# A change to a kernel

A Trainium2 kernel in Tile for eight cores. Each change is traced through the code before it is run; then its result is given, and at the end why.

## The inputs

From the reference program:

~~~python
D_MODEL = 1024
BATCH = 1
SEQ = 1024
DEPTH = 1
GRID_W = 64
HG_HEADS = 4
HG_DK = 128
HG_DV = 128
HG_W = HG_HEADS * HG_DK
HG_CHUNK = 64
AT_HEADS = 8
AT_KV_HEADS = 2
AT_GROUP = AT_HEADS // AT_KV_HEADS
AT_HD = 64
AT_W = AT_HEADS * AT_HD
AT_KV_W = AT_KV_HEADS * AT_HD
Q_BLOCK = 128
ROPE_THETA = 10000.0
ROPE_AXIS_DIM = AT_HD // 2
D_FF = 2816
CONV_W = 3
EPS = 1e-6
IN_SIZES = (HG_W, HG_W, HG_W, HG_W, HG_W,
            AT_W, AT_KV_W, AT_KV_W,
            D_MODEL, D_MODEL)
D_IN = int(sum(IN_SIZES))
IN_SPLITS = tuple(int(v) for v in np.cumsum(IN_SIZES)[:-1])
kernel_name = "hybrid_hgrn2_gqa2drope_convffn_encoder"
_first_inputs = setup_float32
_narrow_inputs = setup_float32
~~~

The reference program's inputs, by name, type and shape, before any split over the cores:

~~~text
x: bfloat16 [1, 1024, 1024]
norm1_g: bfloat16 [1, 1024]
w_in: bfloat16 [1, 1024, 5376]
hg_lb_fwd: bfloat16 [2, 512]
hg_lb_bwd: bfloat16 [2, 512]
hg_onorm_g: bfloat16 [1, 128]
q_norm_g: bfloat16 [1, 64]
k_norm_g: bfloat16 [1, 64]
w_branch_a: bfloat16 [1, 512, 1024]
w_branch_b: bfloat16 [1, 512, 1024]
w_out: bfloat16 [1, 1024, 1024]
norm2_g: bfloat16 [1, 1024]
w_up: bfloat16 [1, 1024, 5632]
conv_w: bfloat16 [1, 3, 5632]
conv_b: bfloat16 [1, 5632]
w_down: bfloat16 [1, 2816, 1024]
~~~

## The kernel

This version passes the check below.

~~~python
from contextlib import ExitStack
from itertools import cycle
import ml_dtypes
import numpy as np
import concourse.bass as bass
from concourse import mybir
from concourse.replica_groups import get_cc_xor_peer_info
BF = mybir.dt.bfloat16
FH = mybir.dt.float16
F32 = mybir.dt.float32
U8 = mybir.dt.uint8
AF = mybir.ActivationFunctionType
OP = mybir.AluOpType
AX = mybir.AxisListType
EPS = 1e-6
GROUPS = [list(range(8))]
def input_shard_spec():
    return {}
def _tables():
    bf = ml_dtypes.bfloat16
    eye = np.eye(128, dtype=np.float32)
    perm = np.stack([eye, eye[::-1]]).astype(bf)
    pos = np.arange(1024)
    inv = 10000.0 ** (-np.arange(0, 32, 2, dtype=np.float32) / 32.0)
    trig = []
    for d in range(2):
        t = pos if d == 0 else 1023 - pos
        cols = []
        for p in (t // 64, t % 64):
            ang = p.astype(np.float32)[:, None] * inv[None, :]
            cols.append((np.cos(ang), np.sin(ang)))
        cos, sin = (np.concatenate([cols[0][j], cols[1][j]], axis=1) for j in range(2))
        cs = np.stack([cos, sin], axis=1)
        trig.append(cs.reshape(8, 128, 64).transpose(1, 0, 2).reshape(128, 512))
    trig = np.stack(trig).astype(np.float16)
    hm = np.ones((8, 130), np.float32)
    hm[0, 0] = 0
    hm[7, 129] = 0
    core = np.concatenate([hm, (np.arange(8) % 2)[:, None].astype(np.float32)], axis=1).astype(bf)
    p = np.arange(128)
    amask = ((p[:, None] <= p[None, :]) & (p[:, None] // 64 == p[None, :] // 64)).astype(np.uint8)
    return perm, trig, core, amask
def kernel(tc, ins, outs):
    nc = tc.nc
    out = outs[0]
    pid = nc.partition_id()
    dirv = pid % 2
    head = pid // 2
    kvh = pid // 4
    perm_np, trig_np, core_np, amask_np = _tables()
    perm_d = nc.inline_tensor(perm_np, "c_perm")
    trig_d = nc.inline_tensor(trig_np, "c_trig")
    core_d = nc.inline_tensor(core_np, "c_core")
    amask_d = nc.inline_tensor(amask_np, "c_amask")
    x = ins["x"][0]
    w_in = ins["w_in"][0]
    w_up = ins["w_up"][0]
    w_down = ins["w_down"][0]
    V, S, G, T, Y = nc.vector, nc.scalar, nc.gpsimd, nc.tensor, nc.sync
    with ExitStack() as es:
        P = es.enter_context(tc.sbuf_pool(name="P", bufs=1))
        W = es.enter_context(tc.sbuf_pool(name="W", bufs=10))
        PS = es.enter_context(tc.psum_pool(name="PS", bufs=1))
        NB = {"s1": 2, "s2": 2, "pv": 1, "b1": 2, "gx": 1}
        def bank(shape, name="pb", tag="b1"):
            return PS.tile(shape, F32, name=name, tag=tag, bufs=NB[tag])
        esA = ExitStack()
        A = esA.enter_context(tc.sbuf_pool(name="A", bufs=1))
        esX = ExitStack()
        X = esX.enter_context(tc.sbuf_pool(name="X", bufs=1))
        perm = P.tile([128, 128], BF, name="perm")
        ident = P.tile([128, 128], BF, name="ident")
        G.dma_start(out=perm[:], in_=perm_d[bass.ds(dirv, 1), :, :].rearrange("a p f -> p (a f)"))
        nident = P.tile([128, 128], BF, name="nident")
        xall = X.tile([128, 8, 1024], BF, name="xall")
        xt = [xall[:, i, :] for i in range(8)]
        mypos = (dirv * (15 - 2 * pid) + pid) % 8
        win = X.tile([128, 8, 576], BF, name="win")
        def xload(i):
            Y.dma_start(out=xt[i][:], in_=x[bass.ds((dirv * (7 - 2 * i) + i) * 128, 128), :])
        def wcols(dst0, off, n):
            Y.dma_start(out=win[:, :, dst0:dst0 + n],
                        in_=w_in[:, bass.ds(off, n)].rearrange("(k p) c -> p k c", p=128))
        for i in range(4):
            xload(i)
        wcols(0, 1024 + dirv * 512 + head * 128, 128)
        wcols(256, 2560 + pid * 64, 64)
        wcols(320, 3072 + kvh * 64, 64)
        wcols(384, 512 + head * 128, 128)
        wcols(512, 3200 + kvh * 64, 64)
        xload(4)
        xload(5)
        xh = X.tile([2, 1024], BF, name="xh")
        Y.dma_start(out=xh[0:1, :], in_=x[bass.ds((pid * 128 + 1023) % 1024, 1), :])
        Y.dma_start(out=xh[1:2, :], in_=x[bass.ds((pid * 128 + 128) % 1024, 1), :])
        wcols(128, head * 128, 128)
        xload(6)
        xload(7)
        vrow = P.tile([128, 3, 128], BF, name="vrow")
        V.memset(vrow[0:32, 0, :], 0.0)
        epsc = P.tile([128, 1], F32, name="epsc")
        V.memset(epsc[:], EPS)
        S.preload_act_table_set("natural_log_exp_and_others")
        S.dma_start(out=vrow[0:8, 0, :], in_=ins["norm1_g"][0].rearrange("(r f) -> r f", f=128))
        S.dma_start(out=ident[:], in_=perm_d[0])
        G.dma_start(out=vrow[16:18, 0, :], in_=ins["hg_lb_fwd"][:, bass.ds(head * 128, 128)])
        G.dma_start(out=vrow[18:20, 0, :], in_=ins["hg_lb_bwd"][:, bass.ds(head * 128, 128)])
        G.dma_start(out=vrow[20:21, 0, :], in_=ins["hg_onorm_g"][:, :])
        G.dma_start(out=vrow[8:16, 0, :], in_=ins["norm2_g"][0].rearrange("(r f) -> r f", f=128))
        gqk = P.tile([128, 2, 64], BF, name="gqk")
        G.dma_start(out=gqk[:, 0, :], in_=ins["q_norm_g"][0:1, :].to_broadcast([128, 64]))
        G.dma_start(out=gqk[:, 1, :], in_=ins["k_norm_g"][0:1, :].to_broadcast([128, 64]))
        trig = A.tile([128, 8, 2, 32], FH, name="trig")
        G.dma_start(out=trig[:], in_=trig_d[bass.ds(dirv, 1), :, :].rearrange("a p (t c d) -> p (a t) c d", t=8, c=2))
        corec = P.tile([128, 131], BF, name="corec")
        G.dma_start(out=corec[:], in_=core_d[bass.ds(pid, 1), :].to_broadcast([128, 131]))
        amask = P.tile([128, 128], U8, name="amask")
        G.dma_start(out=amask[:], in_=amask_d[:, :])
        G.dma_start(out=vrow[0:44, 1, :], in_=ins["conv_w"][0, 0].rearrange("(r f) -> r f", f=128))
        G.dma_start(out=vrow[44:88, 1, :], in_=ins["conv_w"][0, 1].rearrange("(r f) -> r f", f=128))
        G.dma_start(out=vrow[0:44, 2, :], in_=ins["conv_w"][0, 2].rearrange("(r f) -> r f", f=128))
        G.dma_start(out=vrow[44:88, 2, :], in_=ins["conv_b"][0].rearrange("(r f) -> r f", f=128))
        def wtile():
            return W.tile([128, 4096], BF, name="wt", tag="wt")
        gp = []
        for i in range(5):
            t = wtile()
            tv = t[:].rearrange("p (k c) -> p k c", k=8)
            c0 = (2048, 4352, 4864, 3328, 3840)[i]
            Y.dma_start(out=tv, in_=w_in[:, c0:c0 + 512].rearrange("(k p) c -> p k c", p=128))
            gp.append(tv)
        wa = wtile()[:].rearrange("p (k c) -> p k c", k=4)
        Y.dma_start(out=wa, in_=ins["w_branch_a"][0].rearrange("(k p) c -> p k c", p=128))
        wb = wtile()[:].rearrange("p (k c) -> p k c", k=4)
        Y.dma_start(out=wb, in_=ins["w_branch_b"][0].rearrange("(k p) c -> p k c", p=128))
        wo = []
        for o in range(2):
            t = wtile()[:].rearrange("p (k c) -> p k c", k=4)
            Y.dma_start(out=t, in_=ins["w_out"][0][o * 512:(o + 1) * 512, :].rearrange("(k p) c -> p k c", p=128))
            wo.append(t)
        wu, wd = [None] * 11, [None] * 6
        def load_up(i, t, mid=None):
            t = t.rearrange("p (k g c) -> p k g c", k=8, g=2)
            for g in range(2):
                if g and mid:
                    mid()
                c0 = g * 2816 + i * 256
                Y.dma_start(out=t[:, :, g, :], in_=w_up[:, c0:c0 + 256].rearrange("(k p) c -> p k c", p=128))
            wu[i] = t
        def load_down(i, t):
            n = 4 if i < 5 else 2
            t = t.rearrange("p (k c) -> p k c", k=4)
            Y.dma_start(out=t[:, 0:n], in_=w_down[i * 512:i * 512 + n * 128, :].rearrange("(k p) c -> p k c", p=128))
            wd[i] = t
        ffn_order = []
        for i in range(6):
            ffn_order += [(load_up, 2 * i)] + ([(load_up, 2 * i + 1)] if i < 5 else []) + [(load_down, i)]
        onesm = P.tile([128, 128], BF, name="onesm")
        G.memset(onesm[:], 1.0 / 1024)
        onesh = P.tile([128, 128], BF, name="onesh")
        G.memset(onesh[:], 1.0 / 128)
        rmask = A.tile([128, 1024], BF, name="rmask")
        G.memset(rmask[:], 1.0)
        G.memset(rmask[:].rearrange("p (n c) -> p n c", c=64)[:, :, 0:1], 0.0)
        def rsqrt(dst, src, scale=1.0):
            S.activation(dst, src, AF.Ln, scale=scale, bias=epsc[:])
            S.activation(dst, dst, AF.Exp, scale=-0.5)
        uT = P.tile([128, 8, 1024], FH, name="uT", tag="uT")
        stat = A.tile([128, 16], F32, name="stat")
        permr = A.tile([128, 8, 128], FH, name="permr")
        vec = P.tile([128, 24], F32, name="vec")
        g1c, g2c, onc = vec[:, 0:8], vec[:, 8:16], vec[:, 20:21]
        corf = P.tile([128, 131], F32, name="corf")
        hmask, dflag = corf[:, 0:130], corf[:, 130:131]
        lbd = P.tile([128, 8], F32, name="lbd")
        lb, omlb, nomlb = lbd[:, 4:5], lbd[:, 5:6], lbd[:, 6:7]
        sg = A.tile([128, 1024], F32, name="sg", tag="sg")
        qh = A.tile([128, 1024], BF, name="qh")
        tok = A.tile([128, 8, 384], FH, name="tok")
        G.memset(tok[:, :, 320:384], 1.0)
        def sq_act(i):
            jk = A.tile([128, 1024], BF, name="jka", tag="ep")
            S.activation(jk[:], xt[i][:], AF.Square, scale=1.0 / 32, accum_out=stat[:, i:i + 1])
        def sq_dve(i):
            jk = A.tile([128, 1024], BF, name="jkv", tag="en")
            V.scalar_tensor_tensor(out=jk[:], in0=xt[i][:], scalar=1.0 / 1024, in1=xt[i][:],
                                   op0=OP.mult, op1=OP.mult, accum_out=stat[:, i:i + 1])
        def rs(p):
            i = p * 2
            rsqrt(stat[:, 8 + i:10 + i], stat[:, i:i + 2])
            for ii in (i, i + 1):
                V.tensor_scalar(out=permr[:, ii, :], in0=perm[:], scalar1=stat[:, 8 + ii:9 + ii], scalar2=None, op0=OP.mult)
        def tr(p, mid=None):
            for k2 in range(4):
                pt = bank([128, 2, 256], "tps", "s1" if k2 % 2 else "s2")
                for kk_ in range(2):
                    k = k2 * 2 + kk_
                    for q in range(2):
                        T.matmul(pt[:, kk_, q * 128:(q + 1) * 128], lhsT=xt[p * 2 + q][:, k * 128:(k + 1) * 128],
                                 rhs=permr[:, p * 2 + q, :], start=True, stop=True)
                for kk_ in range(2):
                    k = k2 * 2 + kk_
                    dst = uT[:, k, p * 256:(p + 1) * 256]
                    if k2 % 2 == 0:
                        S.activation(dst, pt[:, kk_, :], AF.Copy, scale=g1c[:, k:k + 1])
                    else:
                        V.tensor_scalar(out=dst, in0=pt[:, kk_, :], scalar1=g1c[:, k:k + 1], scalar2=None, op0=OP.mult)
                if k2 == 1 and mid:
                    mid()
        def tokproj(i):
            pp = bank([128, 320], "pp")
            for k in range(8):
                T.matmul(pp[:], lhsT=uT[:, k, i * 128:(i + 1) * 128], rhs=win[:, k, 256:576], start=(k == 0), stop=(k == 7))
            S.activation(tok[:, i, 0:320], pp[:], AF.Copy)
        def projp(pf, p, w0):
            for k in range(8):
                T.matmul(pf[:, (p % 2) * 256:(p % 2 + 1) * 256], lhsT=win[:, k, w0:w0 + 128], rhs=uT[:, k, p * 256:(p + 1) * 256],
                         start=(k == 0), stop=(k == 7))
        def sigmoid_exp(dst, src, tmp, scale=-1.0):
            S.activation(tmp, src, AF.Exp, scale=scale)
            S.activation(tmp, tmp, AF.Ln, bias=1.0)
            S.activation(dst, tmp, AF.Exp, scale=-1.0)
        gl = A.tile([128, 1024], F32, name="gl")
        xT = P.tile([128, 8, 130], BF, name="xT")
        uO = P.tile([128, 8, 130], FH, name="uO")
        ro = X.tile([128, 130], FH, name="ro")
        rsd = X.tile([128, 3], F32, name="rsd")
        rdiag = X.tile([128, 130], FH, name="rdiag")
        ones1 = X.tile([128, 128], FH, name="ones1")
        G.memset(ones1[:], 1.0)
        def own_rs():
            for j, pos in enumerate((mypos, (mypos + 7 + 2 * dirv) % 8, (mypos + 9 - 2 * dirv) % 8)):
                G.tensor_copy(out=rsd[:, j:j + 1], in_=stat[:, bass.ds(pos + 8, 1)])
            for j, c0, n, i0 in ((0, 1, 128, 0), (1, 0, 1, 127), (2, 129, 1, 0)):
                G.tensor_scalar(out=rdiag[:, c0:c0 + n], in0=ident[:, i0:i0 + n], scalar1=rsd[:, j:j + 1], scalar2=None, op0=OP.mult)
        cvec = P.tile([128, 176], F32, name="cvec")
        cwc = [cvec[:, 0:44], cvec[:, 44:88], cvec[:, 88:132]]
        cbc = cvec[:, 132:176]
        def own_tr(q):
            pt = bank([128, 4, 128], "xtp", "s2" if q else "s1")
            for j in range(4):
                k = q * 4 + j
                T.matmul(pt[:, j, :], lhsT=xall[:, bass.ds(mypos, 1), k * 128:(k + 1) * 128].rearrange("p a f -> p (a f)"), rhs=ident[:], start=True, stop=True)
            S.activation(xT[:, q * 4:q * 4 + 4, 1:129], pt[:], AF.Copy)
        def own_halo():
            pt = bank([128, 8, 2], "xhp", "b1")
            for k in range(8):
                T.matmul(pt[:, k, :], lhsT=xh[0:2, k * 128:(k + 1) * 128], rhs=ident[0:2, 0:2], start=True, stop=True)
            S.activation(xT[:, :, 0:130:129], pt[:], AF.Copy)
        cg = A.tile([128, 8, 2, 64], FH, name="cg")
        sgn = A.tile([128, 8, 2, 64], FH, name="sgn")
        ngqk = A.tile([128, 2, 64], BF, name="ngqk")
        G.tensor_scalar(out=ngqk[:], in0=gqk[:], scalar1=-1.0, scalar2=None, op0=OP.mult)
        for ax in range(2):
            for hh in range(2):
                d0 = ax * 32 + hh * 16
                s0 = ax * 32 + (1 - hh) * 16
                for dst, cs, g in ((cg, 0, gqk[:, :, d0:d0 + 16]), (sgn, 1, (gqk if hh else ngqk)[:, :, s0:s0 + 16])):
                    G.tensor_tensor(out=dst[:, :, :, d0:d0 + 16],
                                    in0=trig[:, :, cs:cs + 1, ax * 16:ax * 16 + 16].to_broadcast([128, 8, 2, 16]),
                                    in1=g.unsqueeze(1).to_broadcast([128, 8, 2, 16]), op=OP.mult)
        G.tensor_scalar(out=nident[:], in0=ident[:], scalar1=-1.0, scalar2=None, op0=OP.mult)
        qT = A.tile([128, 1024], FH, name="qT")
        kT = A.tile([128, 1024], FH, name="kT")
        G.memset(qT[64:128, :], 0.0)
        G.memset(kT[64:128, :], 0.0)
        G.memset(kT[64:65, :], 1.0)
        qk_t = {}
        def qk_sum(hf):
            qk = tok[:, hf * 4:hf * 4 + 4, 0:128]
            qsq = A.tile([128, 4, 128], BF, name="qsq", tag="qsq", bufs=1)
            V.tensor_tensor(out=qsq[:], in0=qk, in1=qk, op=OP.mult)
            qms = A.tile([128, 8], F32, name="qms", tag="qms", bufs=2)
            V.tensor_reduce(out=qms[:], in_=qsq[:].rearrange("p t (c d) -> p (t c) d", d=64), axis=AX.X, op=OP.add)
            qk_t[hf] = qms
        def qk_rms(hf):
            rsqrt(qk_t[hf][:], qk_t[hf][:], 1.0 / 64)
        def qk_rope(hf):
            ts = slice(hf * 4, hf * 4 + 4)
            qk = tok[:, ts, 0:128]
            qm2 = qk_t[hf][:].rearrange("p (t c) -> p t c", c=2)
            qn = A.tile([128, 4, 128], FH, name="qn", tag="qn", bufs=2)
            V.tensor_tensor(out=qn[:].rearrange("p t (c d) -> p t c d", d=64),
                            in0=qk.rearrange("p t (c d) -> p t c d", d=64),
                            in1=qm2.unsqueeze(3).to_broadcast([128, 4, 2, 64]), op=OP.mult)
            r1 = A.tile([128, 4, 128], FH, name="r1", tag="r1", bufs=1)
            V.tensor_tensor(out=r1[:], in0=qn[:], in1=cg[:, ts].rearrange("p t c d -> p t (c d)"), op=OP.mult)
            r2 = A.tile([128, 4, 128], FH, name="r2", tag="qsq", bufs=1)
            qn5 = qn[:].rearrange("p t (x h d) -> p (t x) h d", h=2, d=16)
            r25 = r2[:].rearrange("p t (x h d) -> p (t x) h d", h=2, d=16)
            sg5 = sgn[:, ts].rearrange("p t c (x h d) -> p (t c x) h d", h=2, d=16)
            for hh in range(2):
                V.tensor_tensor(out=r25[:, :, hh, :], in0=qn5[:, :, 1 - hh, :], in1=sg5[:, :, hh, :], op=OP.mult)
            qr = A.tile([128, 4, 128], FH, name="qr", tag="qn", bufs=2)
            V.tensor_tensor(out=qr[:], in0=r1[:], in1=r2[:], op=OP.add)
            qk_t[hf] = qr
        def qk_tr(hf):
            pt = bank([128, 512], "qkp", "s2")
            for j in range(4):
                T.matmul(pt[:, j * 128:(j + 1) * 128], lhsT=qk_t[hf][:, j, :], rhs=ident[:], start=True, stop=True)
            S.activation(kT[0:64, hf * 512:(hf + 1) * 512], pt[64:128, :], AF.Copy)
            S.activation(qT[0:64, hf * 512:(hf + 1) * 512], pt[0:64, :], AF.Copy, scale=0.125)
        kk = A.tile([128, 1024], BF, name="kk")
        bc = A.tile([128, 1024], F32, name="bc")
        b3 = bc[:].rearrange("p (n c) -> p n c", c=64)
        al = A.tile([128, 16], F32, name="al")
        kd = A.tile([128, 1024], BF, name="kd")
        qd = A.tile([128, 1024], BF, name="qd")
        graw = P.tile([128, 4, 130], BF, name="graw")
        gexg = P.tile([128, 8, 130], F32, name="gexg")
        gsig = P.tile([128, 20, 130], FH, name="gsig")
        og = P.tile([128, 4, 130], BF, name="og")
        nmx = A.tile([128, 2, 8], F32, name="nmx")
        kd2 = A.tile([128, 1024], BF, name="kd2")
        def smax(i, hf):
            ps = bank([128, 512], "smax", "s1")
            T.matmul(ps[:], lhsT=qT[:, i * 128:(i + 1) * 128],
                     rhs=kT[:, hf * 512:(hf + 1) * 512], start=True, stop=True)
            V.tensor_reduce(out=nmx[:, hf, i:i + 1], in_=ps[:], axis=AX.X, op=OP.max)
        def gate_units():
            n = 0
            for i in range(5):
                for c2 in range(2):
                    pg = bank([128, 2, 130], "pg", ("s2", "s2", "gx", "s1", "pv", "s1", "b1", "b1", "s2", "s2")[n])
                    for j in range(2):
                        c = c2 * 2 + j
                        for k in range(8):
                            T.matmul(pg[:, j, :], lhsT=gp[i][:, k, c * 128:(c + 1) * 128], rhs=uO[:, k, :],
                                     start=(k == 0), stop=(k == 7))
                        if j == 0:
                            yield
                    g0 = (0, 12, 16, 4, 8)[i] + c2 * 2
                    if g0 < 4:
                        S.activation(graw[:, g0:g0 + 2, :], pg[:], AF.Copy)
                    S.activation(gex(g0, g0 + 2), pg[:], AF.Exp, scale=-1.0)
                    n += 1
                    yield
        units = gate_units()
        gexp = []
        def gex(g0, g1):
            if 4 <= g0 < 12:
                return gexg[:, g0 - 4:g1 - 4, :]
            if g0 < 4:
                return gexg[:, g0:g1, :]
            return gexp[0][:, g0 - 12:g1 - 12, :]
        def gate_ln(g0, g1):
            S.activation(gex(g0, g1), gex(g0, g1), AF.Ln, bias=1.0)
        def gate_exp(g0, g1):
            S.activation(gsig[:, g0:g1, :], gex(g0, g1), AF.Exp, scale=-1.0)
        def fill(n=1):
            for _ in range(n):
                next(units, None)
        with tc.manual_schedule(engines={mybir.EngineType.Activation, mybir.EngineType.DVE, mybir.EngineType.PE}):
            vps = bank([128, 8], "vps", "gx")
            sq_act(0)
            V.scalar_tensor_tensor(out=qh[:, 0:512], in0=xt[1][:, 0:512], scalar=1.0 / 1024, in1=xt[1][:, 0:512],
                                   op0=OP.mult, op1=OP.mult, accum_out=stat[:, 1:2])
            sth = A.tile([128, 1], F32, name="sth")
            S.activation(qh[:, 512:1024], xt[1][:, 512:1024], AF.Square, scale=1.0 / 32, accum_out=sth[:])
            V.tensor_tensor(out=stat[:, 1:2], in0=stat[:, 1:2], in1=sth[:], op=OP.add)
            rs(0)
            sq_act(2)
            T.matmul(vps[:, 0:8], lhsT=vrow[0:8, 0, :], rhs=ident[0:8, 0:8], start=True, stop=True)
            V.tensor_copy(out=vec[:, 0:8], in_=vps[:])
            sq_dve(3)
            tr(0, lambda: rs(1))
            tr(1)
            f0 = bank([128, 512], "pf", "pv")
            projp(f0, 0, 0)
            projp(f0, 1, 0)
            def f_sig(hf):
                sl = slice(hf * 512, (hf + 1) * 512)
                S.activation(gl[:, sl], gl[:, sl], AF.Ln, bias=1.0)
                S.activation(sg[:, sl], gl[:, sl], AF.Exp, scale=-1.0)
                G.tensor_scalar(out=kk[:, sl], in0=sg[:, sl], scalar1=nomlb, scalar2=omlb, op0=OP.mult, op1=OP.add)
            def f_ln(hf):
                sl = slice(hf * 512, (hf + 1) * 512)
                S.activation(gl[:, sl], sg[:, sl], AF.Ln, scale=omlb, bias=lb)
            def f_scan(hf):
                sl = slice(hf * 512, (hf + 1) * 512)
                V.tensor_tensor_scan(out=bc[:, sl], data0=rmask[:, sl], data1=gl[:, sl], initial=0.0, op0=OP.mult, op1=OP.add)
                G.tensor_tensor(out=bm[:, hf * 8:hf * 8 + 8, :], in0=b3[:, hf * 8:hf * 8 + 8, :],
                                in1=b3[:, hf * 8:hf * 8 + 8, 31:32].to_broadcast([128, 8, 64]), op=OP.subtract)
            def f_exp(hf):
                sl = slice(hf * 512, (hf + 1) * 512)
                S.activation(en[:, sl], bmf[:, sl], AF.Exp, scale=-1.0)
                G.tensor_tensor(out=kd[:, sl], in0=kk[:, sl], in1=en[:, sl], op=OP.mult)
            def q_sig(hf, pq):
                sl = slice(hf * 512, (hf + 1) * 512)
                sq_ = A.tile([128, 512], F32, name="sq_", tag="sq_")
                sigmoid_exp(sq_[:], pq[:], sq_[:])
                if hf:
                    S.activation(qh[:, sl], pq[:], AF.Copy)
                    G.tensor_tensor(out=qh[:, sl], in0=qh[:, sl], in1=sq_[:], op=OP.mult)
                else:
                    V.tensor_tensor(out=qh[:, sl], in0=pq[:], in1=sq_[:], op=OP.mult)
            def q_exp(hf):
                sl = slice(hf * 512, (hf + 1) * 512)
                S.activation(ep[:, sl], bmf[:, sl], AF.Exp)
                G.tensor_tensor(out=qd[:, sl], in0=qh[:, sl], in1=ep[:, sl], op=OP.mult)
            bm = gl[:].rearrange("p (n c) -> p n c", c=64)
            bmf = gl[:]
            sq_act(4)
            tokproj(0)
            sq_dve(5)
            rs(2)
            tokproj(1)
            vps = bank([128, 32], "vpsb", "gx")
            T.matmul(vps[:, 0:32], lhsT=vrow[0:32, 0, :], rhs=ident[0:32, 0:32], start=True, stop=True)
            V.tensor_copy(out=vec[:, 8:24], in_=vps[:, 8:24])
            V.tensor_copy(out=corf[:], in_=corec[:])
            V.tensor_sub(out=lbd[:, 0:1], in0=vec[:, 16:17], in1=vec[:, 17:18])
            V.tensor_sub(out=lbd[:, 1:2], in0=vec[:, 18:19], in1=vec[:, 19:20])
            V.tensor_sub(out=lbd[:, 2:3], in0=lbd[:, 1:2], in1=lbd[:, 0:1])
            V.scalar_tensor_tensor(out=lbd[:, 4:5], in0=lbd[:, 2:3], scalar=dflag, in1=lbd[:, 0:1], op0=OP.mult, op1=OP.add)
            V.tensor_scalar(out=lbd[:, 5:6], in0=lbd[:, 4:5], scalar1=-1.0, scalar2=None, op0=OP.mult)
            tokproj(2)
            S.activation(gl[:, 0:512], f0[:], AF.Exp, scale=-1.0)
            sigmoid_exp(lbd[:, 4:6], lbd[:, 4:6], lbd[:, 0:2])
            def x67():
                sq_act(6)
                sq_dve(7)
                rs(3)
            tr(2, x67)
            tokproj(3)
            V.tensor_scalar(out=lbd[:, 6:7], in0=lbd[:, 5:6], scalar1=-1.0, scalar2=None, op0=OP.mult)
            ep = A.tile([128, 1024], BF, name="ep", tag="ep")
            en = A.tile([128, 1024], BF, name="en", tag="en")
            q0 = bank([128, 512], "pf", "gx")
            f1 = bank([128, 512], "pf", "pv")
            projp(q0, 0, 128)
            projp(q0, 1, 128)
            f_sig(0)
            tr(3)
            projp(f1, 2, 0)
            qk_sum(0)
            own_rs()
            own_tr(0)
            own_tr(1)
            own_halo()
            qk_rms(0)
            G.tensor_tensor(out=uO[:], in0=xT[:], in1=g1c.unsqueeze(2).to_broadcast([128, 8, 130]), op=OP.mult)
            tokproj(4)
            qk_rope(0)
            q_sig(0, q0)
            ps = bank([128, 130], "rpso", "s1")
            T.matmul(ps[:], lhsT=ones1[:], rhs=rdiag[:], start=True, stop=True)
            tokproj(5)
            S.activation(ro[:], ps[:], AF.Copy)
            tokproj(6)
            f_ln(0)
            tokproj(7)
            V.tensor_tensor(out=uO[:], in0=uO[:], in1=ro[:].unsqueeze(1).to_broadcast([128, 8, 130]), op=OP.mult)
            qk_tr(0)
            f_scan(0)
            projp(f1, 3, 0)
            qk_sum(1)
            qk_rms(1)
            f_exp(0)
            qk_rope(1)
            S.activation(gl[:, 512:1024], f1[:], AF.Exp, scale=-1.0)
            q1 = bank([128, 512], "pf", "gx")
            projp(q1, 2, 128)
            projp(q1, 3, 128)
            smax(0, 0)
            smax(1, 0)
            fill(1)
            qk_tr(1)
            f_sig(1)
            q_exp(0)
            f_ln(1)
            smax(2, 0)
            smax(3, 0)
            vps = bank([128, 176], "vps2", "b1")
            T.matmul(vps[:, 0:88], lhsT=vrow[0:88, 1, :], rhs=ident[0:88, 0:88], start=True, stop=True)
            T.matmul(vps[:, 88:176], lhsT=vrow[0:88, 2, :], rhs=ident[0:88, 0:88], start=True, stop=True)
            S.activation(cvec[:], vps[:], AF.Copy)
        esX.close()
        PT = esA.enter_context(tc.sbuf_pool(name="PT", bufs=1))
        gexp.append(PT.tile([128, 8, 130], F32, name="gexp"))
        nmb = PT.tile([128, 8], FH, name="nmb")
        aT = PT.tile([64, 1026], BF, name="aT")
        G.memset(aT[:, 0:1026:1025], 0.0)
        rden = PT.tile([64, 1024], F32, name="rden")
        def maxrow(hq):
            ts = slice(hq * 4, hq * 4 + 4)
            V.tensor_tensor(out=nmb[:, ts], in0=nmx[:, 0, ts], in1=nmx[:, 1, ts], op=OP.max)
        def putmax(hq):
            pm = bank([128, 512], "pm", "s2")
            for j in range(4):
                i = hq * 4 + j
                T.matmul(pm[64:65, j * 128:(j + 1) * 128], lhsT=nmb[:, i:i + 1], rhs=nident[:], start=True, stop=True)
            S.activation(qT[64:65, hq * 512:(hq + 1) * 512], pm[64:65, :], AF.Copy)
        last_exp = []
        def sexp(hq, kt):
            ps = bank([128, 512], "sexp", "s2")
            T.matmul(ps[:], lhsT=kT[:, kt * 128:(kt + 1) * 128], rhs=qT[:, hq * 512:(hq + 1) * 512], start=True, stop=True)
            pe = PT.tile([128, 512], FH, name="pe", tag="pe", bufs=6)
            last_exp[:] = [S.activation(pe[:], ps[:], AF.Exp)]
            return pe
        def pvmm(pv, kt, pe):
            T.matmul(pv[:], lhsT=tok[:, kt, 256:384], rhs=pe[:], start=(kt == 0), stop=(kt == 7))
        def attdiv(hq, pv):
            sl = slice(hq * 512, (hq + 1) * 512)
            S.activation(rden[:, sl], pv[64:128, :], AF.Ln)
            S.activation(rden[:, sl], rden[:, sl], AF.Exp, scale=-1.0)
            V.tensor_tensor(out=aT[:, 1 + hq * 512:1 + (hq + 1) * 512], in0=pv[0:64, :], in1=rden[:, sl], op=OP.mult)
        kdT = PT.tile([128, 8, 128], BF, name="kdT")
        asb = PT.tile([128, 8, 128], BF, name="asb")
        tn = PT.tile([128, 16, 128], BF, name="tn")
        oT = PT.tile([128, 1026], BF, name="oT")
        G.memset(asb[:], 0.0)
        G.memset(oT[:, 0:1026:1025], 0.0)
        def kdt(q):
            pt = bank([128, 4, 128], "kdp")
            n = 3 if q else 4
            for j in range(n):
                i = q * 4 + j
                T.matmul(pt[:, j, :], lhsT=kd2[:, i * 128:(i + 1) * 128], rhs=ident[:], start=True, stop=True)
            if q:
                T.matmul(pt[0:64, 3, :], lhsT=kd2[:, 896:960], rhs=ident[:], start=True, stop=True)
                S.activation(kdT[0:64, 7, :], pt[0:64, 3, :], AF.Copy)
            S.activation(kdT[:, q * 4:q * 4 + n, :], pt[:, 0:n, :], AF.Copy)
        def intra(q):
            pa = bank([128, 4, 128], "pa", "s1")
            pas.append(pa)
            for j in range(4):
                sl = slice((q * 4 + j) * 128, (q * 4 + j + 1) * 128)
                T.matmul(pa[:, j, :], lhsT=kd[:, sl], rhs=qd[:, sl], start=True, stop=True)
        def amsk(q):
            V.copy_predicated(out=asb[:, q * 4:q * 4 + 4, :], mask=amask[:].unsqueeze(1).to_broadcast([128, 4, 128]), data=pas[q][:])
        pu, pas = {}, []
        def umm(q):
            for o in range(2):
                pu[q, o] = bank([128, 4, 128], "pu%d" % o, "s1" if q else "b1")
            for j in range(8):
                n = q * 8 + j
                if n < 15:
                    hp = (n % 2) * 64
                    T.matmul(pu[q, n % 2][:, j // 2, :], lhsT=kdT[hp:hp + 64, n // 2, :], rhs=tok[hp:hp + 64, n // 2, 128:256],
                             start=True, stop=True)
        def state(n):
            src = pu[n // 8, n % 2][:, (n % 8) // 2, :]
            if n == 0:
                V.tensor_copy(out=tn[:, 1, :], in_=src)
            else:
                V.scalar_tensor_tensor(out=tn[:, n + 1, :], in0=tn[:, n, :], scalar=al[:, n:n + 1], in1=src,
                                       op0=OP.mult, op1=OP.add)
        def omm(hf):
            po = bank([128, 512], "po", "s1" if hf else "b1")
            for j in range(4):
                i = hf * 4 + j
                T.matmul(po[:, j * 128:(j + 1) * 128], lhsT=tok[:, i, 128:256], rhs=asb[:, i, :],
                         start=(j == 0), stop=False, skip_group_check=True)
            for j in range(8):
                n = hf * 8 + j
                if n:
                    T.matmul(po[:, j * 64:(j + 1) * 64], lhsT=tn[:, n, :], rhs=qd[:, n * 64:(n + 1) * 64],
                             start=False, stop=(j == 7), skip_group_check=True)
            if hf:
                V.tensor_copy(out=oT[:, 1 + hf * 512:1 + (hf + 1) * 512], in_=po[:])
            else:
                S.activation(oT[:, 1 + hf * 512:1 + (hf + 1) * 512], po[:], AF.Copy)
        snd = P.tile([128, 8, 130], BF, name="snd")
        recv = P.tile([128, 8, 130], BF, name="recv")
        sndb = P.tile([64, 8, 130], BF, name="sndb")
        recvb = P.tile([64, 8, 130], BF, name="recvb")
        def put(sn, src, i, eng):
            slot = dirv * (7 - 2 * i) + i
            eng.tensor_copy(out=sn[:, bass.ds(slot, 1), :], in_=src[:, i * 128:i * 128 + 130].unsqueeze(1))
        with tc.manual_schedule(engines={mybir.EngineType.PE, mybir.EngineType.DVE}):
            smax(0, 1)
            fill(1)
            smax(1, 1)
            fill(1)
            smax(2, 1)
            fill(1)
            smax(3, 1)
            maxrow(0)
            f_scan(1)
            q_sig(1, q1)
            smax(4, 0)
            fill(1)
            putmax(0)
            smax(4, 1)
            fill(1)
            pv = bank([128, 512], "pv0", "pv")
            pes = []
            for kt in range(8):
                pes.append(sexp(0, kt))
                if kt == 0:
                    G.tensor_tensor(out=al[:, 0:15].unsqueeze(2), in0=bm[:, 0:15, 63:64], in1=b3[:, 1:16, 31:32], op=OP.add)
                    with tc.issue_after(last_exp[0].ins):
                        S.activation(al[:, 0:15], al[:, 0:15], AF.Exp)
                        f_exp(1)
                    kd2v, kdv = (t[:, 0:960].rearrange("p (n c) -> p n c", c=64) for t in (kd2, kd))
                    for n0, n1 in ((0, 8), (8, 15)):
                        G.tensor_tensor(out=kd2v[:, n0:n1, :], in0=kdv[:, n0:n1, :],
                                        in1=al[:, n0:n1].unsqueeze(2).to_broadcast([128, n1 - n0, 64]), op=OP.mult)
                if kt < 6:
                    smax(5 + kt // 2, kt % 2)
                if kt == 2:
                    with tc.issue_after(last_exp[0].ins):
                        q_exp(1)
                if kt in (3, 5):
                    kdt(kt // 4)
                if kt:
                    pvmm(pv, kt - 1, pes[kt - 1])
                if kt == 6:
                    maxrow(1)
                    putmax(1)
                if kt == 6:
                    intra(0)
                    intra(1)
                    amsk(0)
                    amsk(1)
                if kt == 7:
                    umm(0)
                    for n in range(8):
                        state(n)
            pv0, pv = pv, bank([128, 512], "pv1", "gx")
            pes0, pes = pes, []
            for kt in range(8):
                pes.append(sexp(1, kt))
                if kt == 0:
                    pvmm(pv0, 7, pes0[7])
                    attdiv(0, pv0)
                if kt in (1, 2):
                    fill(1)
                if kt >= 2:
                    pvmm(pv, kt - 2, pes[kt - 2])
                if kt == 3:
                    umm(1)
                    for n in range(8, 15):
                        state(n)
                if kt == 5:
                    omm(0)
                    for i in range(3):
                        put(snd, oT, i, G)
                    for i in range(3):
                        put(sndb, aT, i, G)
                if kt in (5, 6):
                    fill(1)
                if kt in (3, 5):
                    with tc.issue_after(last_exp[0].ins):
                        (gate_ln if kt == 3 else gate_exp)(0, 4)
            V.scalar_tensor_tensor(out=og[:], in0=graw[:], scalar=onc, in1=gsig[:, 0:4, :], op0=OP.mult, op1=OP.mult)
            pvmm(pv, 6, pes[6])
            omm(1)
            pvmm(pv, 7, pes[7])
            for i in range(3, 8):
                put(snd, oT, i, V)
            with tc.issue_after(last_exp[0].ins), tc.manual_schedule(engines={mybir.EngineType.Activation}):
                attdiv(1, pv)
                fill(2)
                gate_ln(12, 20)
                fill(2)
                gate_exp(12, 20)
                fill(5)
            for i in range(3, 8):
                put(sndb, aT, i, V)
        with tc.collective(replica_groups=GROUPS, shared_outs=[recv[:], recvb[:]], sems=2) as cc:
            incs = [cc.remote_dma_broadcast_einops(rc[:], sn[:], remote_sem=sem, rearrange="R p S f -> S p R f")
                    for sn, rc, sem in ((snd, recv, cc.sems[0]), (sndb, recvb, cc.sems[1]))]
            for rc, sem, inc in zip((recv, recvb), cc.sems, incs):
                cc.wait_inc(sem, inc, acquire=[rc[:]])
        esA.close()
        ut2 = P.tile([128, 2, 4096], BF, name="ut2", tag="uT")
        W2 = es.enter_context(tc.sbuf_pool(name="W2", bufs=5))
        gate_dma = P.tile([64, 8], BF, name="gate_dma")
        with tc.manual_schedule(engines={mybir.EngineType.SP}):
            def gate_load():
                Y.dma_start(out=gate_dma[:], in_=sndb[:, :, 0])
            for i, (ld, a) in enumerate(ffn_order):
                if i == 5:
                    gate_load()
                if i < 2:
                    ld(a, ut2[:, i, :])
                elif 8 <= i < 13:
                    ld(a, W2.tile([128, 4096], BF, name="wt2", tag="wt2")[:])
                else:
                    ld(a, wtile()[:])
        B = es.enter_context(tc.sbuf_pool(name="B", bufs=1))
        with tc.manual_schedule(engines={mybir.EngineType.Activation, mybir.EngineType.DVE, mybir.EngineType.PE}):
            oh = B.tile([128, 4, 130], BF, name="oh")
            rv = recv[:].rearrange("p (h d) f -> p h d f", d=2)
            V.tensor_tensor(out=oh[:], in0=rv[:, :, 0, 0:130], in1=rv[:, :, 1, 129::-1], op=OP.add)
            osq = B.tile([128, 4, 130], BF, name="osq")
            V.tensor_tensor(out=osq[:], in0=oh[:], in1=oh[:], op=OP.mult)
            sga, sgb = gsig[:, 4:12, :], gsig[:, 12:20, :]
            ohg = B.tile([128, 4, 130], BF, name="ohg")
            rb = B.tile([128, 4, 130], BF, name="rb")
            rbv = recvb[:].rearrange("p (h d) f -> p h d f", d=2)
            V.tensor_copy(out=rb[0:64, :, :], in_=rbv[:, :, 0, :])
            V.tensor_copy(out=rb[64:128, :, :], in_=rbv[:, :, 1, 129::-1])
            G.tensor_tensor(out=ohg[:], in0=oh[:], in1=og[:], op=OP.mult)
            rot = cycle(("s1", "s1", "b1", "b1", "s2", "s2"))
            def rbank(shape, name):
                return bank(shape, name, next(rot))
            ors = B.tile([128, 4, 130], F32, name="ors")
            oa = B.tile([128, 4, 130], BF, name="oa")
            for q in range(2):
                ps = rbank([128, 2, 130], "ops")
                T.matmul(ps[:], lhsT=onesh[:], rhs=osq[:, q * 2:q * 2 + 2, :], start=True, stop=True)
                rsqrt(ors[:, q * 2:q * 2 + 2, :], ps[:])
            fill(1)
            for g0 in (4, 8):
                gate_ln(g0, g0 + 4)
                gate_exp(g0, g0 + 4)
            mT = B.tile([128, 8, 130], BF, name="mT")
            tbs = []
            for c2 in range(4):
                pb_ = rbank([128, 2, 130], "yb")
                for j in range(2):
                    c = c2 * 2 + j
                    for k in range(4):
                        T.matmul(pb_[:, j, :], lhsT=wb[:, k, c * 128:(c + 1) * 128], rhs=rb[:, k, :],
                                 start=(k == 0), stop=(k == 3))
                tb = B.tile([128, 2, 130], F32, name="tb", tag="tb", bufs=4)
                V.tensor_tensor(out=tb[:], in0=sgb[:, c2 * 2:c2 * 2 + 2, :], in1=pb_[:], op=OP.mult)
                if c2 < 2:
                    qs = slice(c2 * 2, c2 * 2 + 2)
                    V.tensor_tensor(out=oa[:, qs, :], in0=ohg[:, qs, :], in1=ors[:, qs, :], op=OP.mult)
                tbs.append(tb)
            for c2 in range(4):
                pa_ = rbank([128, 2, 130], "ya")
                for j in range(2):
                    c = c2 * 2 + j
                    for k in range(4):
                        T.matmul(pa_[:, j, :], lhsT=wa[:, k, c * 128:(c + 1) * 128], rhs=oa[:, k, :],
                                 start=(k == 0), stop=(k == 3))
                ta = B.tile([128, 2, 130], F32, name="ta", tag="ta", bufs=2)
                V.tensor_tensor(out=ta[:], in0=sga[:, c2 * 2:c2 * 2 + 2, :], in1=pa_[:], op=OP.mult)
                (G if c2 % 2 == 0 else V).tensor_tensor(out=mT[:, c2 * 2:c2 * 2 + 2, :], in0=ta[:], in1=tbs[c2][:], op=OP.add)
            hh_ = B.tile([128, 22, 128], BF, name="hh")
            pd = [bank([128, 512], "pd%d" % hf, ("gx", "pv")[hf]) for hf in range(2)]
            pd = {0: pd[0], 1: pd[0], 2: pd[1]}
            x2 = B.tile([128, 8, 130], F32, name="x2")
            x2b = B.tile([128, 8, 128], BF, name="x2b")
            hn = B.tile([128, 8, 130], FH, name="hn")
            hr = B.tile([128, 8, 130], FH, name="hr")
            sq2 = B.tile([128, 8, 130], BF, name="sq2")
            rp = rbank([128, 130], "rp")
            wps = [rbank([128, 2, 130], "wo") for _ in range(4)]
            def wo_mm(c2, ks):
                for j in range(2):
                    c = c2 * 2 + j
                    for k in ks:
                        T.matmul(wps[c2][:, j, :], lhsT=wo[k // 4][:, k % 4, c * 128:(c + 1) * 128], rhs=mT[:, k, :],
                                 start=(k == 0 and j == 0), stop=(k == 7 and j == 1), skip_group_check=True)
            wo_mm(0, range(4))
            wo_mm(1, range(4))
            for c2 in range(4):
                wo_mm(c2, range(4, 8) if c2 < 2 else range(8))
                cs = slice(c2 * 2, c2 * 2 + 2)
                V.tensor_tensor(out=x2[:, cs, :], in0=wps[c2][:], in1=xT[:, cs, :], op=OP.add)
                S.activation(sq2[:, cs, :], x2[:, cs, :], AF.Square)
                G.tensor_tensor(out=hr[:, cs, :], in0=x2[:, cs, :], in1=g2c[:, cs].unsqueeze(2).to_broadcast([128, 2, 130]), op=OP.mult)
                if c2:
                    S.activation(x2b[:, cs.start - 2:cs.start, :], x2[:, cs.start - 2:cs.start, 1:129], AF.Copy)
            G.tensor_copy(out=x2b[:, 6:8, :], in_=x2[:, 6:8, 1:129])
            RAW = 2
            ups = {j: rbank([128, 2, 130], "up") for j in range(RAW)}
            def up_mm(j, src, ks, skip=False):
                for g in (1, 0):
                    for k in ks:
                        T.matmul(ups[j][:, g, :], lhsT=wu[j // 2][:, k, g, (j % 2) * 128:(j % 2) * 128 + 128], rhs=src[:, k, :],
                                 start=(k == 0 and (g == 1 or not skip)), stop=(k == 7 and (g == 0 or not skip)), skip_group_check=skip)
            for k in range(6):
                T.matmul(rp[:], lhsT=onesm[:], rhs=sq2[:, k, :], start=(k == 0), stop=False)
            up_mm(0, hr, range(6), True)
            for k in range(6, 8):
                T.matmul(rp[:], lhsT=onesm[:], rhs=sq2[:, k, :], start=False, stop=(k == 7))
            up_mm(0, hr, range(6, 8), True)
            up_mm(1, hr, range(8))
            def resid(q):
                for c in range(2):
                    o = (q * 2 + c) % 4 if q < 3 else c
                    T.matmul(pd[q][:, o * 128:(o + 1) * 128], lhsT=x2b[:, q * 2 + c, :], rhs=ident[:],
                             start=(o == 0), stop=False, skip_group_check=True)
            for q in range(3):
                resid(q)
            rf = B.tile([128, 130], F32, name="rf")
            rsqrt(rf[:], rp[:])
            S.preload_act_table_set("silu_and_others")
            rh = B.tile([128, 130], FH, name="rh")
            V.tensor_tensor(out=rh[:], in0=rf[:], in1=hmask, op=OP.mult)
            for q in range(2):
                V.tensor_tensor(out=hn[:, q * 4:q * 4 + 4, :], in0=hr[:, q * 4:q * 4 + 4, :],
                                in1=rh[:].unsqueeze(1).to_broadcast([128, 4, 130]), op=OP.mult)
            for j in range(RAW):
                un = B.tile([128, 2, 130], F32, name="un%d" % j, tag="tb", bufs=4)
                V.tensor_tensor(out=un[:], in0=ups[j][:], in1=rh[:].unsqueeze(1).to_broadcast([128, 2, 130]), op=OP.mult)
                ups[j] = un
        COLS = ((0, 256), (256, 256), (512, 256), (768, 256))
        SENDS = ((0, 256, 0), (256, 256, 1), (512, 256, 2), (768, 128, 3), (896, 128, 3))
        def down(j, c0, n):
            o = c0 % 512 if c0 < 768 else 0
            T.matmul(pd[c0 // 256][:, o:o + n], lhsT=hh_[:, j, :], rhs=wd[j // 4][:, j % 4, c0:c0 + n],
                     start=False, stop=(j == 21), skip_group_check=True)
        cv = {}
        def up(j):
            if j < 19:
                ups[j] = rbank([128, 2, 130], "up")
                up_mm(j, hn, range(8))
                return
            ups[j] = {g: rbank([128, 130], "up") for g in (1, 0)}
            for g in (1, 0):
                for k in range(8):
                    T.matmul(ups[j][g][:], lhsT=wu[j // 2][:, k, g, (j % 2) * 128:(j % 2) * 128 + 128], rhs=hn[:, k, :],
                             start=(k == 0), stop=(k == 7))
        def conv(j):
            u = ups.pop(j)
            ps = u if j >= 19 else {g: u[:, g, :] for g in (1, 0)}
            a = {}
            for g in (1, 0):
                ct = g * 22 + j
                a[g] = B.tile([128, 128], F32, name="c0", tag="c0", bufs=4)
                S.activation(a[g][:], ps[g][:, 0:128], AF.Identity, scale=cwc[0][:, ct:ct + 1], bias=cbc[:, ct:ct + 1])
            for g, t in ((1, 1), (0, 1), (1, 2), (0, 2)):
                ct = g * 22 + j
                b = B.tile([128, 128], F32, name="c%d" % t, tag="c%d" % t, bufs=4)
                V.scalar_tensor_tensor(out=b[:], in0=ps[g][:, t:t + 128], scalar=cwc[t][:, ct:ct + 1], in1=a[g][:],
                                       op0=OP.mult, op1=OP.add)
                a[g] = b
            cv[j] = a
        def gate(j):
            c = cv.pop(j)
            sl_ = B.tile([128, 128], F32, name="sl_", tag="sl_", bufs=3)
            S.activation(sl_[:], c[1][:], AF.Silu)
            (G if j < 21 else V).tensor_tensor(out=hh_[:, j, :], in0=c[0][:], in1=sl_[:], op=OP.mult)
        osb = B.tile([128, 1024], BF, name="osb")
        everyt = P.tile([128, 8192], BF, name="every", tag="uT")
        outv = out[0].rearrange("(r p) f -> p r f", p=128)
        with tc.manual_schedule(engines={mybir.EngineType.PE, mybir.EngineType.DVE, mybir.EngineType.Activation}):
            done = 0
            for j in range(22):
                if j >= RAW:
                    up(j)
                conv(j)
                if j >= 1:
                    gate(j - 1)
                while done < (j - 3 if j < 10 else j - 2):
                    down(done, 0, 512)
                    done += 1
            gate(21)
            down(19, 0, 512)
            for j in range(8):
                down(j, 512, 256)
            down(20, 0, 512)
            down(8, 512, 256)
            down(21, 0, 512)
            S.activation(osb[:, 0:256], pd[0][:, 0:256], AF.Copy)
            V.tensor_copy(out=osb[:, 256:512], in_=pd[0][:, 256:512])
            for j in range(9, 22):
                down(j, 512, 256)
            V.tensor_copy(out=osb[:, 512:768], in_=pd[2][:, 0:256])
            S.dma_start(out=outv[:, 0, 0:512], in_=osb[:, 0:512])
            S.dma_start(out=outv[:, 0, 512:768], in_=osb[:, 512:768])
            for c in (6, 7):
                pl = rbank([128, 128], "pd3")
                T.matmul(pl[:], lhsT=x2b[:, c, :], rhs=ident[:], start=True, stop=False)
                for j in range(22):
                    T.matmul(pl[:], lhsT=hh_[:, j, :], rhs=wd[j // 4][:, j % 4, c * 128:c * 128 + 128], start=False, stop=(j == 21))
                if c == 6:
                    V.tensor_copy(out=osb[:, 768:896], in_=pl[:])
                else:
                    S.activation(osb[:, 896:1024], pl[:], AF.Copy)
            S.dma_start(out=outv[:, 0, 768:1024], in_=osb[:, 768:1024])
        ehs = [everyt[:, c0 * 8:(c0 + n) * 8].rearrange("p (r f) -> p r f", r=8) for c0, n in COLS]
        with tc.collective(replica_groups=GROUPS, shared_outs=ehs, sems=4) as cc:
            for arm in tc.SwitchCoreId([mybir.EngineType.Pool, mybir.EngineType.SP], n=128):
                rank = arm.logical % 8
                for c0, n, i in SENDS:
                    if rank:
                        eh, sem = ehs[i], cc.sems[i]
                        peer = get_cc_xor_peer_info(arm.logical, rank)
                        cc.remote_dma(eh[:, rank, c0 % 256:c0 % 256 + n], osb[:, c0:c0 + n], remote_sem=sem, pid=peer.peer_pid,
                                      routing_id=peer.peer_routing_id, dma_engine_mask=peer.peer_dma_mask)
                if rank == 0:
                    cc.wait_entry_barrier(synchronizes=[gate_dma[:]])
                    inc = sum(bin(get_cc_xor_peer_info(arm.logical + r, r).peer_dma_mask).count("1") for r in range(1, 8))
                    for (c0, n), eh, sem in zip(COLS, ehs, cc.sems):
                        cc.wait_inc(sem, inc * (1 + (c0 == 768)), acquire=[eh])
                    with tc.manual_schedule(engines={mybir.EngineType.SP}):
                        for (c0, n), eh in zip(COLS, ehs):
                            Y.dma_start(out=outv[:, 1:8, c0:c0 + n], in_=eh[:, 1:8, :])
~~~

## The check

Each version is built for the chip and then run in the instruction-level simulator with its race detector on. The run must end, and the outputs must be finite and agree with the reference within bounds. A version can fail by a data race, a semaphore race, a deadlock, NaN or inf, wrong values, a read of memory that it has not written, or a refusal by the build. The simulator fills memory that was never written with NaN and refuses most reads of bytes that still belong to an earlier tile. Tile gives a tile its slot at its first write; tiles of one tag take their slots in the order in which the code first writes them, while other ready work may be reordered; a deadlock over slots is found when the kernel is built. The race detector takes semaphore waits and drains, with what follows from them, as order. Queue order serves between TensorE's matmuls and transposes, except in the row-tile case below; on another engine it does not order a compute instruction's write after an earlier compute instruction's read, whatever the distance. It also counts as data races, when nothing orders them, two engines on one PSUM bank and 32-partition quadrant, reads included; two matmuls from different row tiles of one tiling mode into one bank and quadrant; and two Pool instructions in which different Q7 cores both read or both write the same 16 partitions, the cores being counted from each operand's start partition. A wait on an engine's compute instruction covers its earlier compute instructions. Most reads of SBUF or PSUM bytes last written under another tensor's name are refused, padding included.

## Change 1, to the kernel above

~~~diff
--- before.py
+++ after.py
@@ -592,6 +592,8 @@
                     G.tensor_tensor(out=al[:, 0:15].unsqueeze(2), in0=bm[:, 0:15, 63:64], in1=b3[:, 1:16, 31:32], op=OP.add)
                     with tc.issue_after(last_exp[0].ins):
                         S.activation(al[:, 0:15], al[:, 0:15], AF.Exp)
+                if kt == 1:
+                    with tc.issue_after(last_exp[0].ins):
                         f_exp(1)
                     kd2v, kdv = (t[:, 0:960].rearrange("p (n c) -> p n c", c=64) for t in (kd2, kd))
                     for n0, n1 in ((0, 8), (8, 15)):
~~~

### Trace

1. Two lines go into the `kt` loop of the first attention half.
 - The block `if kt == 0:` now ends after `S.activation(al[:, 0:15], al[:, 0:15], AF.Exp)`.
 - A new `if kt == 1:` opens with a fresh `tc.issue_after(last_exp[0].ins)`. It takes `f_exp(1)`, the views `kd2v, kdv`, and the loop over `(0, 8), (8, 15)` that writes `kd2`.
 - Touched: `en`, `kd`, `kd2`, reads of `bmf`, `kk`, `al`. No tile, tag, bank, shape or semaphore is added.

2. Which body does the kd2 loop belong to? `kd2v, kdv = ...` sits one level inside the `if`, so it follows the nearest header, `if kt == 1:`. It runs once, at trip 1. Both names are bound and used there only, so no Python name is missing. Closed by the indentation.

3. Loop by hand.
 - Trip 0: `sexp(0, 0)`; Pool writes `al[:, 0:15]`; ScalarE exponentiates `al` behind exp 0; `smax(5, 0)`.
 - Trip 1: `sexp(0, 1)`; `f_exp(1)` behind exp 1; two kd2 multiplies; `smax(5, 1)`; `pvmm(pv, 0, pes[0])`.
 - Trip 2: `sexp(0, 2)`, `smax(6, 0)`, `q_exp(1)`, `pvmm(pv, 1, ...)`.
 - Trip 3: `sexp(0, 3)`, `smax(6, 1)`, `kdt(0)`, `pvmm(pv, 2, ...)`.
 - Trip 5: `kdt(1)`. Trip 6: `intra`, `amsk`. Trip 7: `umm(0)` and states 0 to 7.

4. Does any reader of the moved results now come before its writer? `kdt(0)` at trip 3 is the first reader of `kd2`: `lhsT=kd2[:, i * 128:(i + 1) * 128]`, columns 0 to 511. `kdt(1)` reads up to `kd2[:, 896:960]`, so 960 is the end, and the writes cover 0:512 and 512:960. `kd[:, 512:1024]` is read first by the kd2 multiply, placed after `f_exp(1)`, and then by `intra(1)` at trip 6. All writers still stand earlier in the trace, so the read-after-write dependencies are recorded. No stale or unwritten read.

5. Is `al` complete when the kd2 multiply reads it? Pool sum in trip 0, ScalarE Exp in place in trip 0, Pool read in trip 1. This crosses Pool to ScalarE to Pool; Tile derives the waits from those accesses. `state` reads `al[:, n:n + 1]` only from trip 7. The Exp is traced once and not repeated. Closed by the untouched Exp line.

6. Can `bmf` have been overwritten before the later `f_exp(1)`? `bm` and `bmf` are both views of `gl`. Its last write is the Pool subtract in `f_scan(1)`, before the loop; afterwards come only reads: the `al` sum, `f_exp(1)`, and `q_exp(1)` at trip 2. The `en` tile was created in the previous block, `bufs=1`, and nothing else takes its tag afterwards. Nothing writes these inputs in between.

7. Could the new edge close a cycle? `last_exp[0]` at trip 1 is the Exp of `ps` from `sexp(0, 1)`. That Exp needs its matmul, which needs `kT`, `qT` with the `putmax(0)` row, an `s2` slot and a `pe` slot. None of these needs `kd`, `kd2` or `en`. PE is in manual order, and its first instruction needing `kd2` is `kdt(0)`, behind `sexp(0, 3)`. So `f_exp(1)` waits on exp 1, the (8, 15) kd2 multiply waits on `f_exp(1)`, `kdt(0)` waits on the (0, 8) multiply and `kdt(1)` on the (8, 15) one: one direction.

8. Slots around that wait: is anything starved? `s2` has two slots, released by each score Exp, with no reliance on `kd2`. `pe` has six; by trip 3 four are written, and `pvmm` 0 and 1 precede `kdt(0)`. `smax` takes `s1`, released by the DVE reduces, which precede `amsk` in DVE order. `kdt` takes `b1`, whose previous holders include the `vps2` bank, read by ScalarE, and gate fills, none waiting on the moved work. No slot cycle.

9. Pool neighbours: the moved Pool multiplies start at partition 0 and span 128, like the `al` sum, so each Q7 core keeps its own partitions. ScalarE's moved Exp is SBUF to SBUF, so it adds no PSUM access. The Trainium skill allows plain elementwise products on GpSimd in SBUF; operands and dtypes are those of the same instructions earlier.

10. Values: the same expressions on the same inputs, only later. `Exp` stays in the set preloaded. ScalarE stays automatic in this block, so the edge only bars hoisting ahead of exp 1.

11. No fault is found. The riskiest access is `kdt(0)` on PE reading `kd2`, now two trips after its writers instead of three; the line `if kt in (3, 5):` keeps it after them, with a tracked dependency. Forecast: the version passes, with at most a timing shift.

Verdict before the run: it passes the check (chance of passing: 96 in 100).

### Result

The version passed the check.

## Why change 1 passed

A near version read memory that it had not written, or went out of bounds:

~~~text
concourse.bass_interp.WorkerFailure: Worker process crashed during simulation: 1 (exit code 1), 2 (exit code 1), 3 (exit code 1), 4 (exit code 1), 5 (exit code 1), 6 (exit code 1), 7 (exit code 1), 8 (exit code 1)
Worker 1 raised RuntimeError: Attempt to read data for sbuf tensor kd_228 (id: 55) accessed memory that's uninitialized
(The other workers' errors are in this exception's `raised`, and on stderr.)
~~~

From that version to this one:

~~~diff
--- before.py
+++ after.py
@@ -593,11 +593,11 @@
                     with tc.issue_after(last_exp[0].ins):
                         S.activation(al[:, 0:15], al[:, 0:15], AF.Exp)
+                if kt == 1:
+                    with tc.issue_after(last_exp[0].ins):
+                        f_exp(1)
                     kd2v, kdv = (t[:, 0:960].rearrange("p (n c) -> p n c", c=64) for t in (kd2, kd))
                     for n0, n1 in ((0, 8), (8, 15)):
                         G.tensor_tensor(out=kd2v[:, n0:n1, :], in0=kdv[:, n0:n1, :],
                                         in1=al[:, n0:n1].unsqueeze(2).to_broadcast([128, n1 - n0, 64]), op=OP.mult)
-                if kt == 1:
-                    with tc.issue_after(last_exp[0].ins):
-                        f_exp(1)
                 if kt < 6:
                     smax(5 + kt // 2, kt % 2)
~~~

The place most easily broken is the order between `f_exp(1)` and the multiplies that fill `kd2`. `f_exp(1)` ends in `G.tensor_tensor(out=kd[:, sl], in0=kk[:, sl], in1=en[:, sl], op=OP.mult)`, the only writer of `kd[:, 512:1024]`. The second multiply, `n0, n1 = 8, 15`, reads `kdv` columns 512 to 959.

In this version both stand under `if kt == 1:`, `f_exp(1)` first, so Tile traces a write and then a read and derives the order. The later readers of `kd2` and `kd` come after as well: `kdt(0)` at trip 3, `kdt(1)` at trip 5, `intra(0)` and `intra(1)` at trip 6.

The near version left the multiplies in trip 0 and put `f_exp(1)` alone in trip 1. The (8, 15) multiply was then traced before any write of that half. Dependencies follow the order of the code, so nothing made it wait for the later writer, and the simulator stopped on `kd_228` as uninitialized. The message names the tensor and not the instruction, but the printed code leaves one reader: `kd[:, 512:1024]` is read only by that multiply and by `intra(1)`, and `intra(1)` at trip 6 is traced after `f_exp(1)` in both versions. The repair puts `f_exp(1)` ahead of the multiplies, which thereby move from trip 0 to trip 1. The rule comes from the code and the message: Tile orders accesses as traced and does not look ahead for a writer.

On a chip. No chip run of this version is shown, and a pass in the simulator leaves that open.

The trace in hindsight. The forecast was right. Step 4 decided it: it names the kd2 multiply as first reader of `kd[:, 512:1024]`, "placed after `f_exp(1)`", and the near version's message shows what that order prevents. Its ranges recount correctly: 0:512 and 512:960, with `kd2[:, 896:960]` the last read.

In step 11 the count "two trips after its writers instead of three" holds for `kdt(0)` at trip 3 against trip 1, but it calls this the riskiest access; the closest read is the (8, 15) multiply in the same trip 1, right behind `f_exp(1)`. Only the ranking is off.

Step 8 is false in one clause: no gate fill holds `b1` before `kdt`. Each gate bank takes two `fill(1)` calls, and six such calls precede the loop, so only the first three banks, tagged `s2`, `s2` and `gx`, have been used; the fills tagged `b1` are the seventh and eighth. The earlier `b1` holders are `tokproj`, `own_halo` and `vps2`, all read by ScalarE, so the conclusion that no slot cycle arises is unaffected.

The pass settles, for the simulator, the doubts over slots and the new edge in steps 7 and 8.

To carry over. When a producer call is moved to a later loop trip, find the first reader of each range it writes and check that the reader is still traced after it; Tile makes no read wait for a writer that stands later in the code.
